# Modulated residual block with depthwise convolution, pooling, retention and feed-forward parts

A Trainium2 kernel in raw Bass, and a series of changes to it. Each change is traced through the code, then its result is given.

The kernel keeps the activations on chip and runs one instruction stream per engine; the streams are ordered against one another by counting semaphores. TensorE multiplies split high and low operands into four PSUM banks; ScalarE, VectorE and GpSimd copy, normalise and combine the results, and most readers free their bank through `left`. In the convolution part, VectorE sums 31 taps for chunks 0 and 2 to 5 and 25 taps for chunks 6 and 7, accumulating in `ps_bc` and `ps_stat`, while GpSimd takes chunk 1 and the other six taps of chunks 6 and 7. `tap_done` and `pool_tap` count those steps. Eight matmuls with `ones` then add the chunks of `cv_acc` into `bank[0]`, and VectorE centers `cv_acc` with that sum once `mean_done` is 1.

## The inputs

The reference program's inputs, by name, type and shape:

~~~text
x: float32 [1, 512, 1024]
c: float32 [1, 1024]
ctx: float32 [1, 256, 1024]
c_ctx: float32 [1024]
norm_g: float32 [2, 1024]
w_mod: float32 [2, 1024, 3072]
b_mod: float32 [2, 3072]
cv_w_in: float32 [1, 1024, 3072]
cv_dw: float32 [1, 31, 1024]
cv_db: float32 [1, 1024]
cv_ln_g: float32 [1, 1024]
cv_ln_b: float32 [1, 1024]
cv_w_out: float32 [1, 1024, 1024]
pl_w_in: float32 [1, 1024, 2048]
pl_w_grp: float32 [1, 4, 256, 256]
pl_scale: float32 [1, 1024]
pl_w_out: float32 [1, 1024, 1024]
ml_w_in: float32 [0, 1024, 1728]
ml_q_norm: float32 [0, 384]
ml_kv_norm: float32 [0, 256]
ml_w_uq: float32 [0, 384, 1536]
ml_w_ukv: float32 [0, 256, 2048]
ml_nope_norm: float32 [0, 2, 128]
ml_rope_norm: float32 [0, 2, 64]
ml_w_out: float32 [0, 1024, 1024]
ch_w_in: float32 [0, 1024, 3072]
ch_ln_g: float32 [0, 1024]
ch_ln_b: float32 [0, 1024]
ch_w_s: float32 [0, 8, 128, 128]
ch_b_s: float32 [0, 128, 8]
ch_w_out: float32 [0, 1024, 1024]
c_2: float32 [1, 1024]
w_ada_2: float32 [2, 1024, 6144]
b_ada_2: float32 [2, 6144]
norm_mix_g_2: float32 [2, 1024]
norm_ffn_g_2: float32 [2, 1024]
w_fourier_out_2: float32 [1, 1024, 1024]
w_ret_in_2: float32 [1, 1024, 6144]
w_ret_out_2: float32 [1, 2048, 1024]
w_ffn_in_2: float32 [2, 1024, 5632]
w_ffn_out_2: float32 [2, 2816, 1024]
final_norm_g_2: float32 [1024]
w_ada_final_2: float32 [1024, 2048]
b_ada_final_2: float32 [2048]
~~~

## The kernel

This version passes the check below. Parts that the changes do not touch are left out, as marked.

~~~python
from contextlib import ExitStack
import numpy as np
import concourse.bass as bass
from concourse import mybir
F32 = mybir.dt.float32
F32R = mybir.dt.float32r
ALU = mybir.AluOpType
ACT = mybir.ActivationFunctionType
P = 128
T = 512
D = 1024
DC = D // P
EPS = 1e-6
TAPS = 31
HALO = TAPS // 2
ROW = T + 2 * HALO
WINDOWS = (2, 4, 8, 16)
PAD = WINDOWS[-1] // 2
GROUPS = 4
GD = D // GROUPS
HEADS = 4
DK = D // HEADS
DV = 2 * DK
FF = -(-8 * D // (3 * 256)) * 256
FC = FF // P
PARTS = (8, 8, FC - 16)
SLOTS = 4
UNIT = 1024
MOD_COLS = 20 * DC
MOD_GROUPS = MOD_COLS // 4
MOD_1 = 12
V_C = 0
V_BIAS = V_C + 2 * DC
V_GAIN = V_BIAS + MOD_COLS
V_DW = V_GAIN + 7 * DC
V_DB = V_DW + TAPS * DC
V_LNG = V_DB + DC
V_LNB = V_LNG + DC
V_POOL = V_LNB + DC
V_COLS = V_POOL + DC
DVE_CHUNKS = ((0,), (2, 3), (4, 5), (6, 7))
POOL_TAPS = 6
ACT_TAPS = 13
BUSY = {"std": 1, "norm": 2, "conv": 6, "squares": 3, "layer norm": 4, "first norm": 4}
SHIFT = [3 * DC * n for n in range(7)]
G_START, G_AB, G_GATE, G_WAIT = 4, 4, 2, 2
W_FIRST = G_START + G_AB + G_GATE
G_SUMS = W_FIRST + G_WAIT
SECOND = [g for g in range(G_START) if g % 2] + [W_FIRST]
def product_of(c, m):
    return m - 1 if c == 1 else TAPS - 1 + (c - 6) * (POOL_TAPS - 1) + m - 1
def sums_before(c, m):
    n = product_of(c, m) - 2
    if n < TAPS - 1:
        return n + 2
    return TAPS + (n - (TAPS - 1)) // (POOL_TAPS - 1) + 1 + (n - (TAPS - 1)) + 1
def place_count(g):
    return sum((n in SECOND) == (g in SECOND) for n in range(g))
def place_before(g):
    return max((n + 1 for n in range(g) if (n in SECOND) == (g in SECOND)), default=None)
def starts(parts):
    at, found = 0, {}
    for name, n in parts:
        found[name] = at
        at += n
    return found, at
def head_order(of):
    out = []
    for h in range(HEADS):
        out += [of("qk", h), of("v", h), of("sc", h)]
        if h:
            out.append(of("ro", h - 1))
        out += [of("g", h), of("av", h)] if h < HEADS - 1 else [of("av", h), of("g", h)]
    return out + [of("ro", HEADS - 1)]
def both_ffn(layer, n_in, n_out):
    return [x for p, n in enumerate(PARTS)
            for x in ((f"in{layer}{p}", n_in(n)), (f"out{layer}{p}", n_out))]
# ... lines 78 to 88 left out
UH, RH = U0["qk2"] - U0["qk1"], R0["qk2"] - R0["qk1"]
# ... lines 90 to 94 left out
ZH = Z0["q2"] - Z0["q1"]
# ... lines 96 to 99 left out
ZRH = ZR0["q2"] - ZR0["q1"]
STATS = ["n0", "cv", "n1", "n2", "n3", "n4"] + [f"h{h}" for h in range(HEADS)] + ["n5", "n6"]
ST = {name: i for i, name in enumerate(STATS)}
# ... lines 103 to 105 left out
def build_program(nc, t):
    with ExitStack() as ctx:
        sem = lambda name: ctx.enter_context(nc.semaphore(name))
        sb = lambda name, shape, dt=F32: ctx.enter_context(nc.sbuf_tensor(name, shape, dt))
# ... lines 110 to 134 left out
        def phase(*parts):
            with ExitStack() as s:
                return [s.enter_context(nc.sbuf_tensor(n, shape, dt)) for n, shape, dt in parts]
# ... lines 138 to 158 left out
        ps = lambda name: ctx.enter_context(nc.psum_tensor(name, [P, T], F32))
# ... lines 160 to 189 left out
        def wait_unit(eng, name, n, i=0, per=SLOTS):
            eng.wait_ge(unit_used, per * i + (U0[name] + n + 1))
        def wait_left(eng, name, n, i=0, per=SLOTS):
            eng.wait_ge(left[n % SLOTS], (per // SLOTS) * i + ((R0[name] + n) // SLOTS + 1))
        def at(buf, i):
            return buf[:, i, :] if isinstance(i, int) else buf[:, bass.ds(i, 1), :].rearrange("p a n -> p (a n)")
        block = ctx.enter_context(nc.Block())
        @block.sync
        def _(sp):
            def four(name, a, first, width=UNIT, i=0, per_u=SLOTS, per_a=SLOTS, fresh=False):
                for s in range(SLOTS):
                    if not fresh:
                        sp.wait_ge(lo_done, per_u * i + (U0[name] + s + 1 - SLOTS))
                    src = a[bass.ds(per_a * i + (first + s), 1)].rearrange("a p n -> p (a n)")
                    sp.dma_start(w_raw[:, s, 0:width], src).then_inc(raw_in[s], 16)
            def later(name, n):
                U0[f"{name}+{n}"] = U0[name] + SLOTS * n
                return f"{name}+{n}"
            def mods(g, i=0, per=1):
                if g > G_SUMS:
                    sp.wait_ge(msum_step, DC * per * i + DC * (g - G_SUMS))
                elif place_before(g):
                    sp.wait_ge(mrow_done, per * i + place_before(g))
                for s in range(SLOTS):
                    src = t["w_mods"][bass.ds(SLOTS * per * i + (SLOTS * g + s), 1)].rearrange("a p n -> p (a n)")
                    sp.dma_start(mods_place(g)[:, s, :], src).then_inc(mods_in[g in SECOND][s], 16)
            sp.dma_start(vec[:], t["vectors"]).then_inc(vec_in, 16)
            mods(0)
            mods(1)
# ... lines 219 to 231 left out
            g += G_GATE
            sp.wait_ge(lo_done, U0["cv_out"])
            mods(g)
            mods(g + 1)
# ... lines 236 to 282 left out
            def mask_load(h):
                sp.dma_start(mask[:], t["decay"][bass.ds(h, 1)].rearrange("a p n -> p (a n)")).then_inc(mask_in, 16)
            sp.wait_ge(zl_ready, Z0["f02"] + PARTS[2])
            sp.dma_start(rot[:], t["rotary"]).then_inc(rot_in, 16)
# ... lines 287 to 304 left out
        def _(pool):
# ... lines 306 to 315 left out
            def lo_part(u, s):
                pool.wait_ge(hi_done, u + 1)
                pool.tensor_tensor(w_lo[:, s, :], w_raw[:, s, :], w_hi[:, s, :].bitcast(F32),
                                   ALU.subtract).then_inc(lo_done, 1)
# ... lines 320 to 323 left out
            pool.memset(rows[:, :, 0:HALO], 0.0)
            pool.memset(rows[:, :, HALO + T:ROW], 0.0).then_inc(halo_ready, 1)
            def y_and_lo_parts(i, k):
                for q in range(2):
# ... lines 328 to 333 left out
                    pool.tensor_tensor(cv_y[:, at_y:at_y + T], cv_g[:, 2 * q, :], cv_g[:, 2 * q + 1, :],
                                       ALU.mult).then_inc(y_ready, 1)
                    if i:
                        for m in range(2):
                            tap(k + 2 * q + m)
                lo_part(SLOTS * i + 7, 3)
            def tap(k):
                product = (sq, diag)[(k - 1) % 2]
                if k < ACT_TAPS:
                    pool.wait_ge(pool_tap, k)
                    pool.tensor_scalar(product[:], cv_y[:, ROW + k:ROW + k + T],
                                       vec[:, V_DW + DC * k + 1:V_DW + DC * k + 2], None,
                                       ALU.mult).then_inc(product_ready, 1)
                pool.wait_ge(product_ready, k)
                if k >= ACT_TAPS:
                    pool.wait_ge(pool_tap, k)
                pool.tensor_tensor(cv_acc[:, 1, :], cv_acc[:, 1, :], product[:], ALU.add).then_inc(pool_tap, 1)
            y_and_lo_parts(0, 0)
            pool.wait_ge(y_ready, 2)
            pool.tensor_scalar(cv_acc[:, 1, :], cv_y[:, ROW:ROW + T], vec[:, V_DW + 1:V_DW + 2],
                               vec[:, V_DB + 1:V_DB + 2], ALU.mult, ALU.add).then_inc(pool_tap, 1)
            for i in range(1, 4):
                y_and_lo_parts(i, 4 * i - 3)
# ... lines 357 to 362 left out
            for k in range(ACT_TAPS + 8, TAPS):
                tap(k)
            pool.wait_ge(tap_done, 2 * TAPS)
            steps = TAPS
            for c in (6, 7):
                part = cv_y[:, (c - 6) * ROW:(c - 6) * ROW + T]
                pool.wait_ge(pool_tap, TAPS)
                pool.wait_ge(y_ready, c + 1)
                pool.tensor_scalar(part, cv_y[:, c * ROW:c * ROW + T], vec[:, V_DW + c:V_DW + c + 1], None,
                                   ALU.mult).then_inc(pool_tap, 1)
                for m in range(1, POOL_TAPS):
                    steps += 1
                    n = product_of(c, m)
                    pool.wait_ge(product_ready, n + 1)
                    pool.wait_ge(pool_tap, steps)
                    pool.tensor_tensor(part, part, (sq, diag)[n % 2][:], ALU.add).then_inc(pool_tap, 1)
                steps += 1
            first = U0["cv_out"]
# ... lines 381 to 384 left out
        def _(act):
            def refill(name, s, i=0, per=SLOTS):
                u = U0[name] + s + SLOTS
                if u >= N_UNITS:
                    return
                act.wait_ge(raw_in[u % SLOTS], 16 * (per // SLOTS) * i + 16 * (u // SLOTS + 1))
                act.wait_ge(unit_used, per * i + (u + 1 - SLOTS))
                act.activation(w_hi[:, u % SLOTS, :], w_raw[:, u % SLOTS, :], ACT.Copy).then_inc(hi_done, 1)
            def mods(g):
                mcol(g - 1)
                act.wait_ge(mrow_done, g + 1)
                act.activation(mrow[:], ps_mrow[:], ACT.Copy).then_inc(mrow_copied, 1)
            def mcol(g):
                act.wait_ge(mcol_done, g + 1)
                if isinstance(g, int):
                    dst = mraw[:, 4 * g:4 * g + 4]
                else:
                    act.wait_ge(const_ready, 1)
                    dst = mraw[:, bass.ds(4 * g, 4)]
                act.activation(dst, ps_mcol[:, 0:4], ACT.Copy).then_inc(mcol_copied, 1)
            def square(stat, c, src, i=0, per=0):
                if SS0[stat] + c:
                    act.wait_ge(sum_step, per * i + (SS0[stat] + c))
                if c == 0 and ST[stat]:
                    act.wait_ge(stat_done, i + ST[stat])
                act.activation(sq[:], src, ACT.Square).then_inc(sq_ready, 1)
            def load_table(function):
                act.activation(spare[:], eps[:], function)
            def std(stat, n):
                act.wait_ge(stat_done, stat + 1)
                act.wait_ge(const_ready, 1)
                act.activation(stdev[:], ps_stat[:, 0:4], ACT.Sqrt, bias=eps[:], scale=1.0 / n).then_inc(std_ready, 1)
            def norm(n):
                for c in range(DC):
                    act.wait_ge(m_ready, DC * n + c + 1)
                    act.activation(h_hi[:, c, :], m_buf[:, c % 2, :], ACT.Identity,
                                   bias=mod[:, SHIFT[n] + c:SHIFT[n] + c + 1]).then_inc(hh_ready, 1)
            def hi(dst, q):
                act.activation(dst, z_buf[:, q, :], ACT.Copy).then_inc(zh_ready, 1)
# ... lines 424 to 437 left out
            act.activation(c_2[:], vec[:, V_C + DC:V_C + 2 * DC], ACT.Silu)
            act.activation(c_pad[:, :, 0], vec[:, V_C:V_C + DC], ACT.Silu).then_inc(c_ready, 1)
            act.wait_ge(mrow_done, 1)
            act.activation(mrow[:], ps_mrow[:], ACT.Copy).then_inc(mrow_copied, 1)
# ... lines 442 to 474 left out
            def products(k, n, c=1):
                for m in range(k, k + n):
                    act.wait_ge(pool_tap, sums_before(c, m))
                    if (c, m) == (1, ACT_TAPS):
                        act.wait_ge(product_ready, ACT_TAPS - 1)
                    act.activation((sq, diag)[product_of(c, m) % 2][:], cv_y[:, c * ROW + m:c * ROW + m + T], ACT.Copy,
                                   scale=vec[:, V_DW + DC * m + c:V_DW + DC * m + c + 1]).then_inc(product_ready, 1)
            for j in range(DC):
                wait_unit(act, "cv_g", j)
# ... lines 484 to 506 left out
            for c in range(DC):
                act.wait_ge(centered, c + 1)
                if c >= 2:
                    act.wait_ge(pair_sum, c // 2)
                act.activation((sq, ssum)[c % 2][:], cv_acc[:, c, :], ACT.Square).then_inc(sq_ready, 1)
            std(ST["cv"], D)
            load_table(ACT.Silu)
            for c in range(DC + 1):
                if c < DC:
                    act.wait_ge(scaled, c + 1)
                    act.activation(cv_acc[:, c, :], cv_acc[:, c, :], ACT.Silu, bias=vec[:, V_LNB + c:V_LNB + c + 1],
                                   scale=vec[:, V_LNG + c:V_LNG + c + 1]).then_inc(ln_silu, 1)
                if c:
                    act.wait_ge(z_ready, ZR0["cv"] + c)
# ... lines 521 to 615 left out
            def gate_silu(name, s, h=0):
                wait_unit(act, name, s, h, UH)
                act.activation(sg[:, s, :], bank[s][:], ACT.Silu).then_inc(left[s], 1)
                refill(name, s, h, UH)
            def copy_result(h):
                for j in range(4):
                    act.wait_ge(tile_done, 8 * h + (TD_HEAD + 4 + j + 1))
                    act.activation(yh[:, j, :], bank[j][:], ACT.Copy).then_inc(left[j], 1)
            def head_squares(h):
                for j in range(4):
                    act.wait_ge(centered, 4 * h + (DC + j + 1))
                    square("h0", j, yh[:, j, :], h, SS0["h1"] - SS0["h0"])
# ... lines 628 to 683 left out
        def _(v):
            steps = {"mod": 0}
            def add_bias(a, n):
                v.wait_ge(mcol_copied, -(-(a + n) // 4))
                v.tensor_tensor(mod[:, a:a + n], mraw[:, a:a + n], vec[:, V_BIAS + a:V_BIAS + a + n],
                                ALU.add).then_inc(mod_step, 1)
                steps["mod"] += 1
            def prepare(n):
                add_bias(SHIFT[n], 2 * DC)
                v.wait_ge(mod_step, steps["mod"])
                v.scalar_tensor_tensor(aff[:], mod[:, SHIFT[n] + DC:SHIFT[n] + 2 * DC], 1.0,
                                       vec[:, V_GAIN + n * DC:V_GAIN + (n + 1) * DC], ALU.add,
                                       ALU.mult).then_inc(mod_step, 1)
                steps["mod"] += 1
            def gate(n, j):
                c = SHIFT[n] + 2 * DC + j
                return mod[:, c:c + 1]
            def add_square(stat, c, i=0, per=0, per_sq=0):
                v.wait_ge(sq_ready, per_sq * i + (SQ0[stat] + c + 1))
                if SS0[stat] + c:
                    v.wait_ge(sum_step, per * i + (SS0[stat] + c))
                if c == 0:
                    v.tensor_copy(ssum[:], sq[:]).then_inc(sum_step, 1)
                else:
                    v.tensor_tensor(ssum[:], ssum[:], sq[:], ALU.add).then_inc(sum_step, 1)
            def spread(stat):
                v.wait_ge(std_ready, stat + 1)
                v.reciprocal(rstd[:], stdev[:]).then_inc(rstd_ready, 1)
                v.wait_ge(rstd_ready, stat + 1)
                for j in range(4):
                    v.tensor_scalar(diag[:, j * P:(j + 1) * P], ident[:], rstd[:, j:j + 1], None,
                                    ALU.mult).then_inc(diag_ready, 1)
            def norm(n, stat, lo=True):
                if n == 0:
# ... lines 718 to 724 left out
                for c in range(DC + 1):
                    if c < DC:
                        if c >= 2:
                            v.wait_ge(hl_ready if lo else out_ready, (DC * n if lo else 0) + c - 1)
                        v.scalar_tensor_tensor(m_buf[:, c % 2, :], x[:, c, :], aff[:, c:c + 1], ps_bc[:],
                                               ALU.mult, ALU.mult).then_inc(m_ready, 1)
                    if c and lo:
                        v.wait_ge(hh_ready, DC * n + c)
                        v.scalar_tensor_tensor(h_lo[:, c - 1, :], m_buf[:, (c - 1) % 2, :],
                                               mod[:, SHIFT[n] + c - 1:SHIFT[n] + c],
                                               h_hi[:, c - 1, :].bitcast(F32), ALU.add,
                                               ALU.subtract).then_inc(hl_ready, 1)
            def sum_mods(g, i=0):
                steps0 = DC * (g - G_SUMS)
                v.wait_ge(mcol_done, i + g)
                for k in range(DC):
                    part = mods_ring[:, k // 2, (k % 2) * T:(k % 2 + 1) * T]
                    if k % 2 == 0:
                        v.wait_ge(mods_in[0][k // 2], 16 * i + (16 * place_count(g) + 16))
                    if k == 0:
                        v.tensor_scalar(mrow[:], part, c_2[:, 0:1], None, ALU.mult).then_inc(msum_step, 1)
                    else:
                        v.wait_ge(msum_step, DC * i + (steps0 + k))
                        v.scalar_tensor_tensor(mrow[:], part, c_2[:, k:k + 1], mrow[:], ALU.mult,
                                               ALU.add).then_inc(msum_step, 1)
            def z_free(z, i=0, per=0):
                if not isinstance(i, int) or per * i + z >= 2:
                    v.wait_ge(zl_ready, per * i + (z - 1))
            def lo(dst, hi, z, q, i=0, per=0):
                v.wait_ge(zh_ready, per * i + (z + 1))
                v.tensor_tensor(dst, z_buf[:, q, :], hi, ALU.subtract).then_inc(zl_ready, 1)
            def out(name, n, stat, per_unit=1, g=None):
                for j in range(DC):
                    if g is not None and j % SLOTS == 0:
                        sum_mods(g + j // SLOTS)
                    wait_unit(v, name, j // per_unit)
                    v.scalar_tensor_tensor(x[:, j, :], bank[j % SLOTS][:], gate(n, j), x[:, j, :],
                                           ALU.mult, ALU.add).then_inc(left[j % SLOTS], 1)
                    if stat is not None and j < DC - 1:
                        add_square(stat, j)
            for c in range(DC - 1):
                add_square("n0", c)
            norm(0, 0)
            done = 0
            for chunks in DVE_CHUNKS:
                first = POOL_TAPS if chunks == (6, 7) else 0
                pieces = [(c, 0, T) for c in chunks] if len(chunks) > 1 else [(chunks[0], a, T // 2) for a in (0, T // 2)]
                v.wait_ge(y_ready, chunks[-1] + 1)
                acc = lambda q, n: (ps_bc, ps_stat)[q][:, 0:n]
                for q, (c, a, n) in enumerate(pieces):
                    at_y, weight = c * ROW + a + first, V_DW + DC * first + c
                    if done:
                        v.wait_ge(tap_done, done - 1 + q)
                    v.tensor_scalar(acc(q, n), cv_y[:, at_y:at_y + n], vec[:, weight:weight + 1],
                                    vec[:, V_DB + c:V_DB + c + 1],
                                    ALU.mult, ALU.add).then_inc(tap_done, 1)
                last = TAPS - 1 if chunks != DVE_CHUNKS[-1] else TAPS
                with v.Fori(first + 1, last) as k:
                    for q, (c, a, n) in enumerate(pieces):
                        v.wait_ge(tap_done, len(pieces) * k + (done + q + 1 - len(pieces) * (first + 1)))
                        v.scalar_tensor_tensor(acc(q, n), cv_y[:, bass.ds(k + (c * ROW + a), n)],
                                               vec[:, bass.ds(DC * k + (V_DW + c), 1)], acc(q, n),
                                               ALU.mult, ALU.add).then_inc(tap_done, 1)
                if last < TAPS:
                    for q, (c, a, n) in enumerate(pieces):
                        at_y, weight = c * ROW + a + last, V_DW + DC * last + c
                        v.wait_ge(tap_done, done + len(pieces) * (last - first - 1) + q + 1)
                        v.scalar_tensor_tensor(cv_acc[:, c, a:a + n], cv_y[:, at_y:at_y + n],
                                               vec[:, weight:weight + 1], acc(q, n),
                                               ALU.mult, ALU.add).then_inc(tap_done, 1)
                done += len(pieces) * (TAPS - first)
            for q, c in enumerate(DVE_CHUNKS[-1]):
                v.wait_ge(tap_done, done + q - 1)
                v.wait_ge(pool_tap, TAPS + (q + 1) * POOL_TAPS)
                v.tensor_tensor(cv_acc[:, c, :], acc(q, T), cv_y[:, q * ROW:q * ROW + T], ALU.add).then_inc(tap_done, 1)
            add_bias(SHIFT[0] + 2 * DC, DC)
            v.wait_ge(mean_done, 1)
            for c in range(DC + 1):
                if c < DC:
                    v.scalar_tensor_tensor(cv_acc[:, c, :], bank[0][:], -1.0 / D, cv_acc[:, c, :],
                                           ALU.mult, ALU.add).then_inc(centered, 1)
                if c >= 2 and c % 2 == 0:
                    v.wait_ge(sq_ready, SQ0["cv"] + c)
                    if c > 2:
                        v.wait_ge(sq_used, c // 2 - 1)
                    v.tensor_tensor(diag[:], sq[:], ssum[:], ALU.add).then_inc(pair_sum, 1)
            spread(ST["cv"])
            v.wait_ge(bc_done, ST["cv"] + 1)
            for c in range(DC + 2):
                if c < DC:
                    v.tensor_tensor(cv_acc[:, c, :], cv_acc[:, c, :], ps_bc[:], ALU.mult).then_inc(scaled, 1)
                if 1 <= c <= DC:
                    n = c - 1
                    v.wait_ge(ln_silu, n + 1)
                    z_free(Z0["cv"] + n)
                    v.tensor_tensor(z_buf[:, n % 2, :], cv_acc[:, n, :], cv_g[:, n, :], ALU.mult).then_inc(z_ready, 1)
                if c >= 2:
                    n = c - 2
                    lo(f_lo[:, n, :], f_hi[:, n, :].bitcast(F32), Z0["cv"] + n, n % 2)
            v.wait_ge(mod_step, steps["mod"])
            g = G_SUMS
            out("cv_out", 0, "n1", g=g)
            g += 2
            norm(1, ST["n1"])
            v.memset(pl_v[:], 0.0).then_inc(win_step, 1)
            ws = 1
            add_bias(SHIFT[1] + 2 * DC, DC)
            v.wait_ge(cnt_in, 16)
            for j in range(DC):
                if j % SLOTS == 0:
                    sum_mods(g)
                    g += 1
                w = WINDOWS[j // 2]
                wait_left(v, "pl_v", j)
                src, span, length = pl_v[:, j % 2, :], 1, T + 2 * PAD
                while span < w:
                    length -= span
                    dst = pl_s[:, span.bit_length() % 2, :]
                    v.tensor_tensor(dst[:, 0:length], src[:, 0:length], src[:, span:span + length],
                                    ALU.add).then_inc(win_step, 1)
                    ws += 1
                    v.wait_ge(win_step, ws)
                    src, span = dst, 2 * span
                first = PAD - w // 2
                z_free(Z0["pv"] + j)
                v.tensor_tensor(z_buf[:, j % 2, :], src[:, first:first + T], pl_cnt[:, j // 2, :],
                                ALU.mult).then_inc(win_step, 1)
                ws += 1
                v.wait_ge(win_step, ws)
# ... lines 854 to 859 left out
            for j in range(DC + 1):
                if j < DC:
                    wait_unit(v, "pl_grp", j // 2)
                    wait_left(v, "pl_g", j)
                    z_free(Z0["pg"] + j)
                    v.scalar_tensor_tensor(z_buf[:, j % 2, :], bank[j % SLOTS][:], vec[:, V_POOL + j:V_POOL + j + 1],
                                           pl_g[:, j, :], ALU.mult, ALU.mult).then_inc(left[j % SLOTS], 1)
                if j:
                    n = j - 1
# ... lines 869 to 881 left out
            for k in range(GROUPS):
# ... lines 883 to 889 left out
                v.scalar_tensor_tensor(z_buf[:, 0, :], bank[bv][:], sign[:, 0:1], s_buf[:, 0, :], ALU.mult,
                                       ALU.add).then_inc(z_ready, 1)
                z_free(Z0["fr"] + 2 * k + 1)
                v.scalar_tensor_tensor(z_buf[:, 1, :], bank[bv][:], sign[:, 1:2], s_buf[:, 0, :], ALU.mult,
                                       ALU.add).then_inc(left[bv], 1)
                wait_left(v, "fr_2", 3 * k + 2)
                v.tensor_copy(z_buf[0:1, 1, :], bank[bn][0:1, :]).then_inc(left[bn], 1)
# ... lines 897 to 905 left out
            def ffn(layer, n, stat, g=None):
                for p, chunks in enumerate(PARTS):
                    name, z0 = f"in{layer}{p}", Z0[f"f{layer}{p}"]
                    with v.Fori(0, chunks // 2) as i:
                        if g is not None:
                            sum_mods(g, i)
                        for q in range(2):
# ... lines 913 to 915 left out
                            v.tensor_tensor(z_buf[:, q, :], bank[2 * q + 1][:], s_buf[:, q, :],
                                            ALU.mult).then_inc(left[2 * q + 1], 1)
                            lo(at(f_lo, 2 * i + q), at(f_hi, 2 * i + q).bitcast(F32), z0 + q, q, i, 2)
                    if g is not None:
# ... lines 920 to 929 left out
            SSH = SS0["h1"] - SS0["h0"]
            def rotary(half, h, n):
# ... lines 932 to 935 left out
                wait_unit(v, f"qk{n}", 2 * half + 1, h, UH)
                wait_left_own = lambda b: v.wait_ge(left[b], (RH // SLOTS) * h + (R0[f"qk{n}"] // SLOTS + 1))
                if not (n == 0 and half == 0):
                    v.wait_ge(z_ready, ZRH * h + zr_before(n, half))
                v.tensor_tensor(m_buf[:, 0, :], b0[:], rot[:, 0, :], ALU.mult).then_inc(rot_step, 1)
                v.tensor_tensor(m_buf[:, 1, :], b1[:], rot[:, 1, :], ALU.mult).then_inc(rot_step, 1)
                v.wait_ge(rot_step, 4 * h + (steps0 + 2))
                z_free(z0, h, ZH)
                v.tensor_tensor(z_buf[:, 0, :], m_buf[:, 0, :], m_buf[:, 1, :], ALU.subtract).then_inc(z_ready, 1)
                v.wait_ge(z_ready, ZRH * h + (zr + 1))
                v.tensor_tensor(m_buf[:, 0, :], b0[:], rot[:, 1, :], ALU.mult).then_inc(left[2 * half], 1)
                v.tensor_tensor(m_buf[:, 1, :], b1[:], rot[:, 0, :], ALU.mult).then_inc(left[2 * half + 1], 1)
                wait_left_own(2 * half)
                wait_left_own(2 * half + 1)
                z_free(z0 + 1, h, ZH)
                v.tensor_tensor(z_buf[:, 1, :], m_buf[:, 0, :], m_buf[:, 1, :], ALU.add).then_inc(z_ready, 1)
                for q in range(2):
                    lo(qk_lo[:, 2 * half + q, :], qk_hi[:, 2 * half + q, :].bitcast(F32), z0 + q, q, h, ZH)
            def zr_before(n, half):
                if n == 0:
                    return ZR0["qk0"] + 2
                return ZR0["q1"] if half == 0 else ZR0["k1"]
            def head_rest(h, n):
# ... lines 959 to 963 left out
                for j in range(5):
                    if j < 4:
                        v.wait_ge(tile_done, 8 * h + (TD_HEAD + 8 * n + j + 1))
                        z_free(Z0[f"p{n}"] + j, h, ZH)
                        v.tensor_tensor(z_buf[:, j % 2, :], bank[j][:], mask[:, (3 - j) * P:(3 - j) * P + T],
                                        ALU.mult).then_inc(left[j], 1)
                    if j:
                        m = j - 1
                        lo(f_lo[:, 4 + m, :], f_hi[:, 4 + m, :].bitcast(F32), Z0[f"p{n}"] + m, m % 2, h, ZH)
                if n:
                    for j in range(DC):
                        wait_unit(v, f"ro{n - 1}", j // 2, h, UH)
                        v.scalar_tensor_tensor(x[:, j, :], bank[j % SLOTS][:], gate(4, j), x[:, j, :],
                                               ALU.mult, ALU.add).then_inc(left[j % SLOTS], 1)
            def head_sum(h):
                ss = SS0["h0m"]
                for j in range(4):
                    wait_left(v, f"av{h}", j) if isinstance(h, int) else wait_left(v, "av0", j, h, RH)
                v.wait_ge(sum_step, SSH * h + ss)
                v.tensor_tensor(ssum[:], yh[:, 0, :], yh[:, 1, :], ALU.add).then_inc(sum_step, 1)
                for j in (2, 3):
                    v.wait_ge(sum_step, SSH * h + (ss + j - 1))
                    v.tensor_tensor(ssum[:], ssum[:], yh[:, j, :], ALU.add).then_inc(sum_step, 1)
            def head_center(h):
                v.wait_ge(mean_done, h + 2)
                for j in range(4):
                    v.scalar_tensor_tensor(yh[:, j, :], ps_bc[:], -1.0 / DV, yh[:, j, :],
                                           ALU.mult, ALU.add).then_inc(centered, 1)
                for j in range(3):
                    add_square("h0", j, h, SSH, 4)
            def head_result(h, i, z0):
                for j in range(4):
                    if isinstance(h, int):
                        wait_left(v, f"g{h}", j)
                    v.tensor_tensor(yh[:, j, :], yh[:, j, :], sg[:, j, :], ALU.mult).then_inc(scaled, 1)
                v.wait_ge(bc_done, h + (ST["h0"] + 1))
                for j in range(5):
                    if j < 4:
                        v.wait_ge(scaled, 4 * h + (DC + j + 1))
                        z_free(z0 + j, i, ZH)
                        v.tensor_tensor(z_buf[:, j % 2, :], yh[:, j, :], ps_bc[:], ALU.mult).then_inc(z_ready, 1)
                    if j:
                        m = j - 1
# ... lines 1007 to 1030 left out
        def _(pe):
            def three(out, w_h, w_l, m_h, m_l, start, stop):
                pe.matmul(out, w_h, m_h, start=start, stop=False)
                pe.matmul(out, w_h, m_l, start=False, stop=False)
                return pe.matmul(out, w_l, m_h, start=False, stop=stop)
            def bank_ready(name, n, i=0, per=SLOTS):
                before = (R0[name] + n) // SLOTS
                if not isinstance(i, int) or before:
                    pe.wait_ge(left[n % SLOTS], (per // SLOTS) * i + before)
            def unit_ready(name, n, i=0, per=SLOTS):
                pe.wait_ge(lo_done, per * i + (U0[name] + n + 1))
            def tile(s, k, a_hi, a_lo, chunks, offset=0):
                w = slice((offset + k) * P, (offset + k + 1) * P)
                return three(bank[s][:], w_hi[:, s, w], w_lo[:, s, w], a_hi[:, k, :], a_lo[:, k, :],
                             k == 0, k == chunks - 1)
            def four_tiles(name, first, a_hi, a_lo, chunks=DC, i=0, ready=None, together=SLOTS):
                done = chunks // 2 if ready else 0
                for s0 in range(0, SLOTS, together):
# ... lines 1049 to 1064 left out
            def h_part(n):
                return lambda k: pe.wait_ge(hl_ready, DC * n + k + 1)
            def z_part(name):
                return lambda k: pe.wait_ge(zl_ready, Z0[name] + k + 1)
            def mrow_sums(g, i=0, per=1):
                for s in range(SLOTS):
# ... lines 1071 to 1080 left out
            def mcol(g, i=0, per=1):
                if g < G_SUMS:
                    pe.wait_ge(mrow_copied, per * i + (g + 1))
                else:
                    pe.wait_ge(msum_step, DC * per * i + DC * (g + 1 - G_SUMS))
                if g:
                    pe.wait_ge(mcol_copied, per * i + g)
                for j in range(4):
                    last = pe.matmul(ps_mcol[:, j:j + 1], mrow[:, j * P:(j + 1) * P], ones[:, 0:1],
                                     start=True, stop=True)
                last.then_inc(mcol_done, 1)
            def mods(g, i=0, per=1):
                mcol(g - 1, i, per)
                mrow_sums(g, i, per)
            def keep_busy(n):
                for _ in range(n):
                    pe.matmul(ps_mrow[:], ones[:], vec[:, 0:T], start=True, stop=True)
            def columns(src, start, stop):
                for j in range(4):
                    last = pe.matmul(ps_stat[:, j:j + 1], src[:, j * P:(j + 1) * P], ones[:, 0:1],
                                     start=start and j == 0, stop=stop and j == 3)
                return last
            def stat(name, i=0, per=0, per_sq=0):
                n = 4 if name[0] == "h" else DC
                pe.wait_ge(sum_step, per * i + (SS0[name] + n - 1))
                columns(ssum, True, False)
                pe.wait_ge(sq_ready, per_sq * i + (SQ0[name] + n))
                columns(sq, False, True).then_inc(stat_done, 1)
                if name[0] == "n" and name != "n0":
                    keep_busy(BUSY["std"])
            def spread(s):
                for j in range(4):
                    pe.wait_ge(diag_ready, 4 * s + (j + 1))
                    last = pe.matmul(ps_bc[:, j * P:(j + 1) * P], ones[:], diag[:, j * P:(j + 1) * P],
                                     start=True, stop=True)
                last.then_inc(bc_done, 1)
            def mean(n):
                pe.wait_ge(sum_step, n)
                pe.matmul(ps_bc[:], ones[:], ssum[:], start=True, stop=True).then_inc(mean_done, 1)
            def out(name, a_hi, a_lo, ready, g, together=SLOTS):
                four_tiles(name, 0, a_hi, a_lo, ready=ready, together=together)
                mcol(g)
                four_tiles(name, SLOTS, a_hi, a_lo)
                mcol(g + 1)
            pe.wait_ge(c_ready, 1)
            pe.wait_ge(const_ready, 1)
            mrow_sums(0)
            for g in range(1, G_START):
                mods(g)
                if g == 2:
                    stat("n0")
            spread(ST["n0"])
            mcol(G_START - 1)
            keep_busy(BUSY["first norm"])
            g = G_START
            four_tiles("cv_ab", 0, h_hi, h_lo, ready=h_part(0), together=2)
            mrow_sums(g)
            with pe.Fori(1, 4) as i:
                four_tiles("cv_ab", 0, h_hi, h_lo, i=i)
                mods(g + 1, i - 1)
            g += G_AB
            for b in range(2):
                four_tiles("cv_g", SLOTS * b, h_hi, h_lo)
                mods(g)
                g += 1
            assert g + G_WAIT == MOD_1
            mods(g)
            mods(g + 1)
            g += G_WAIT
            mcol(g - 1)
            pe.wait_ge(tap_done, 6 * TAPS)
            bank_ready("cv_out", 0)
            for c in (0, 2, 3, 4, 5, 1, 6, 7):
                if c == 1:
                    pe.wait_ge(pool_tap, TAPS)
                if c == 6:
                    keep_busy(BUSY["conv"])
                if c >= 6:
                    pe.wait_ge(tap_done, 6 * TAPS + 2 * (TAPS - POOL_TAPS) + c - 5)
                last = pe.matmul(bank[0][:], ones[:], cv_acc[:, c, :], start=c == 0, stop=c == DC - 1)
            last.then_inc(mean_done, 1)
            keep_busy(BUSY["squares"])
            for c in range(DC // 2):
                pe.wait_ge(pair_sum, c + 1)
                columns(diag, c == 0, c == DC // 2 - 1).then_inc(stat_done if c == DC // 2 - 1 else sq_used, 1)
                keep_busy(1)
            spread(ST["cv"])
            keep_busy(BUSY["layer norm"])
            out("cv_out", f_hi, f_lo, z_part("cv"), g)
            g += 2
            stat("n1")
            spread(ST["n1"])
            keep_busy(BUSY["norm"])
            for name in ("pl_v", "pl_g"):
                for b in range(2):
                    four_tiles(name, SLOTS * b, h_hi, h_lo, ready=h_part(1) if (name, b) == ("pl_v", 0) else None)
                    mcol(g)
                    g += 1
            for k in range(GROUPS):
                unit_ready("pl_grp", k)
                for d in range(2):
                    bank_ready("pl_grp", 2 * k + d)
                    for c in range(2):
                        w = slice(c * GD + d * P, c * GD + (d + 1) * P)
                        pe.wait_ge(zl_ready, Z0["pv"] + 2 * k + c + 1)
                        last = three(bank[(2 * k + d) % SLOTS][:], w_hi[:, k, w], w_lo[:, k, w],
                                     f_hi[:, 2 * k + c, :], f_lo[:, 2 * k + c, :], c == 0, c == 1)
                last.then_inc(unit_used, 1)
            out("pl_out", h_hi, h_lo, z_part("pg"), g, together=2)
            g += 2
            stat("n2")
            spread(ST["n2"])
            keep_busy(BUSY["norm"])
            pe.wait_ge(fr_const_lo, 1)
            for k in range(DC):
                pe.wait_ge(hl_ready, DC * 2 + k + 1)
                gg, c = k % 4 // 2, k % 2
                for tok in range(4):
                    if k % 4 == 0:
                        bank_ready("fr_1", k + tok)
                    cols = slice(tok * P, (tok + 1) * P)
                    last = three(bank[tok][:, gg * GD:(gg + 1) * GD], h_hi[:, k, cols], h_lo[:, k, cols],
                                 fr_hi[:, c, :], fr_lo[:, c, :], c == 0, c == 1)
                    if k % 4 == 3:
                        last.then_inc(tile_done, 1)
# ... lines 1206 to 1209 left out
            for k in range(GROUPS):
# ... lines 1211 to 1213 left out
                for part in range(3):
                    n = 3 * k + part
                    bank_ready("fr_2", n)
                    rows = bank[n % SLOTS][0:1, :] if part == 1 else bank[n % SLOTS][:]
                    c = k * GD + (0, P, P)[part]
# ... lines 1219 to 1259 left out
            SSH = SS0["h1"] - SS0["h0"]
            def qk_units(h, units):
                for s in units:
                    unit_ready("qk1", s, h, UH)
                    bank_ready("qk1", s, h, RH)
                    for k in range(DC):
                        last = tile(s, k, h_hi, h_lo, DC)
                    last.then_inc(unit_used, 1)
# ... lines 1268 to 1292 left out
                def share(u, d, k):
                    w = slice((4 * d + k) * P, (4 * d + k + 1) * P)
                    return three(bank[(2 * u + d) % SLOTS][:], w_hi[:, u, w], w_lo[:, u, w], f_hi[:, k, :],
                                 f_lo[:, k, :], k == 0, k == 3)
# ... lines 1297 to 1315 left out
            def gate(h, n, units=range(SLOTS)):
                for s in units:
                    unit_ready(f"g{n}", s, h, UH)
                    bank_ready(f"g{n}", s, h, RH)
                    for k in range(DC):
                        last = tile(s, k, h_hi, h_lo, DC)
                    last.then_inc(unit_used, 1)
            def result(h, n):
                pe.wait_ge(zl_ready, ZH * h + (Z0[f"p{n}"] + 4))
                for j in range(4):
                    bank_ready(f"av{n}", j, h, RH)
                    cols = slice(j * P, (j + 1) * P)
                    for s in range(4):
                        last = three(bank[j][:], v_hi[:, s, cols], v_lo[:, s, cols], f_hi[:, 4 + s, :],
                                     f_lo[:, 4 + s, :], s == 0, s == 3)
                    last.then_inc(tile_done, 1)
# ... lines 1332 to 1361 left out
TD_HEAD = 8 + 3 * GROUPS - 2
def tiles_of(w):
    k, n = w.shape
    return w.reshape(k // P, P, n // P, P).transpose(2, 1, 0, 3).reshape(n // P, P, k)
def columns(v):
    return v.reshape(-1, P).T
# ... lines 1368 to 1431 left out
def kernel(**inputs):
    import concourse.bacc as bacc
    from concourse.bass_utils import run_bass_kernel_spmd
    arrays = {n: np.ascontiguousarray(v) for n, v in layout({k: np.asarray(v) for k, v in inputs.items()}).items()}
    arrays.update(tables())
    nc = bacc.Bacc("TRN2", target_bir_lowering=False, num_devices=1)
    t = {n: nc.dram_tensor(n + "_in", v.shape, F32, kind="ExternalInput").ap() for n, v in arrays.items()}
    t["y_t"] = nc.dram_tensor("y_t", (P, DC, T), F32, kind="ExternalOutput").ap()
    build_program(nc, t)
    y = run_bass_kernel_spmd(nc, [{n + "_in": v for n, v in arrays.items()}], core_ids=[0]).results[0]["y_t"]
    return np.ascontiguousarray(y.transpose(1, 0, 2).reshape(D, T).T[None])
~~~

## The check

Each version is built for the chip and then run in the instruction-level simulator with its race detector on. The run must end, and the outputs must be finite and agree with the reference within bounds. A version can fail by a data race (a PSUM bank conflict among them), a semaphore race, a deadlock, NaN or inf, wrong values, a read of memory that it has not written, or a refusal by the build. The simulator fills memory that was never written with NaN and refuses most reads of bytes that still belong to an earlier tile.

## Change 1, to the kernel above

~~~diff
--- before.py
+++ after.py
@@ -770,38 +770,27 @@
                 first = POOL_TAPS if chunks == (6, 7) else 0
                 pieces = [(c, 0, T) for c in chunks] if len(chunks) > 1 else [(chunks[0], a, T // 2) for a in (0, T // 2)]
                 v.wait_ge(y_ready, chunks[-1] + 1)
-                acc = lambda q, n: (ps_bc, ps_stat)[q][:, 0:n]
-                for q, (c, a, n) in enumerate(pieces):
+                for c, a, n in pieces:
                     at_y, weight = c * ROW + a + first, V_DW + DC * first + c
-                    if done:
-                        v.wait_ge(tap_done, done - 1 + q)
-                    v.tensor_scalar(acc(q, n), cv_y[:, at_y:at_y + n], vec[:, weight:weight + 1],
+                    v.tensor_scalar(cv_acc[:, c, a:a + n], cv_y[:, at_y:at_y + n], vec[:, weight:weight + 1],
                                     vec[:, V_DB + c:V_DB + c + 1],
                                     ALU.mult, ALU.add).then_inc(tap_done, 1)
-                last = TAPS - 1 if chunks != DVE_CHUNKS[-1] else TAPS
-                with v.Fori(first + 1, last) as k:
+                with v.Fori(first + 1, TAPS) as k:
                     for q, (c, a, n) in enumerate(pieces):
                         v.wait_ge(tap_done, len(pieces) * k + (done + q + 1 - len(pieces) * (first + 1)))
-                        v.scalar_tensor_tensor(acc(q, n), cv_y[:, bass.ds(k + (c * ROW + a), n)],
-                                               vec[:, bass.ds(DC * k + (V_DW + c), 1)], acc(q, n),
-                                               ALU.mult, ALU.add).then_inc(tap_done, 1)
-                if last < TAPS:
-                    for q, (c, a, n) in enumerate(pieces):
-                        at_y, weight = c * ROW + a + last, V_DW + DC * last + c
-                        v.wait_ge(tap_done, done + len(pieces) * (last - first - 1) + q + 1)
-                        v.scalar_tensor_tensor(cv_acc[:, c, a:a + n], cv_y[:, at_y:at_y + n],
-                                               vec[:, weight:weight + 1], acc(q, n),
+                        v.scalar_tensor_tensor(cv_acc[:, c, a:a + n], cv_y[:, bass.ds(k + (c * ROW + a), n)],
+                                               vec[:, bass.ds(DC * k + (V_DW + c), 1)], cv_acc[:, c, a:a + n],
                                                ALU.mult, ALU.add).then_inc(tap_done, 1)
                 done += len(pieces) * (TAPS - first)
             for q, c in enumerate(DVE_CHUNKS[-1]):
                 v.wait_ge(tap_done, done + q - 1)
                 v.wait_ge(pool_tap, TAPS + (q + 1) * POOL_TAPS)
-                v.tensor_tensor(cv_acc[:, c, :], acc(q, T), cv_y[:, q * ROW:q * ROW + T], ALU.add).then_inc(tap_done, 1)
+                v.tensor_tensor(cv_acc[:, c, :], cv_acc[:, c, :], cv_y[:, q * ROW:q * ROW + T], ALU.add).then_inc(tap_done, 1)
             add_bias(SHIFT[0] + 2 * DC, DC)
             v.wait_ge(mean_done, 1)
             for c in range(DC + 1):
                 if c < DC:
-                    v.scalar_tensor_tensor(cv_acc[:, c, :], bank[0][:], -1.0 / D, cv_acc[:, c, :],
+                    v.scalar_tensor_tensor(cv_acc[:, c, :], ps_bc[:], -1.0 / D, cv_acc[:, c, :],
                                            ALU.mult, ALU.add).then_inc(centered, 1)
                 if c >= 2 and c % 2 == 0:
                     v.wait_ge(sq_ready, SQ0["cv"] + c)
@@ -1149,7 +1138,6 @@
             g += G_WAIT
             mcol(g - 1)
             pe.wait_ge(tap_done, 6 * TAPS)
-            bank_ready("cv_out", 0)
             for c in (0, 2, 3, 4, 5, 1, 6, 7):
                 if c == 1:
                     pe.wait_ge(pool_tap, TAPS)
@@ -1157,7 +1145,7 @@
                     keep_busy(BUSY["conv"])
                 if c >= 6:
                     pe.wait_ge(tap_done, 6 * TAPS + 2 * (TAPS - POOL_TAPS) + c - 5)
-                last = pe.matmul(bank[0][:], ones[:], cv_acc[:, c, :], start=c == 0, stop=c == DC - 1)
+                last = pe.matmul(ps_bc[:], ones[:], cv_acc[:, c, :], start=c == 0, stop=c == DC - 1)
             last.then_inc(mean_done, 1)
             keep_busy(BUSY["squares"])
             for c in range(DC // 2):
~~~

The change keeps the VectorE tap sums in `cv_acc` instead of `ps_bc` and `ps_stat`, takes the mean through `ps_bc`, and drops `bank_ready("cv_out", 0)`. Two things are to be checked: whether each `tap_done` wait covers the write of the `cv_acc` piece read next, and whether every earlier reader of `ps_bc` has finished before the mean matmuls write it.

The first three groups have two pieces of 31 taps, 62 `tap_done` increments each; the group `(6, 7)` makes 2 × 25 = 50, so `done` ends at 236. At trip `k = first + 1` the wait asks for `done + q + 1`, the number of the `tensor_scalar` that began piece `q`, and each further trip raises it by two, to that piece's previous write. VectorE's queue is strict FIFO, as the Trainium skill's PSUM page states, so each target covers its own piece. The final additions wait for 235 and 236, the last tap writes of chunks 6 and 7.

`norm(0, 0)` reads `ps_bc` eight times, each read raising `m_ready`. Its step `c = 8` waits for `hh_ready` 8, which ScalarE raises only behind `m_ready` 8, so all eight reads are complete before VectorE's first tap. TensorE waits for `tap_done` 186 before the first mean matmul, hence behind those reads. These matmuls no longer touch `bank[0]`, so the dropped wait guards nothing for them, and the centering reads `ps_bc` behind `mean_done` 1. The next writer of `ps_bc`, `spread(ST["cv"])`, waits for `diag_ready`, which goes back through `std_ready`, `stat_done` and `pair_sum` to the square that waits for `centered` 8, so it comes after all eight centering reads.

Verdict: it passes the check.

Result: the version passed the check.

## Change 2, to the kernel above

~~~diff
--- before.py
+++ after.py
@@ -796,7 +796,7 @@
             for q, c in enumerate(DVE_CHUNKS[-1]):
                 v.wait_ge(tap_done, done + q - 1)
                 v.wait_ge(pool_tap, TAPS + (q + 1) * POOL_TAPS)
-                v.tensor_tensor(cv_acc[:, c, :], acc(q, T), cv_y[:, q * ROW:q * ROW + T], ALU.add).then_inc(tap_done, 1)
+                v.tensor_tensor(cv_acc[:, c, :], cv_acc[:, c, :], cv_y[:, q * ROW:q * ROW + T], ALU.add).then_inc(tap_done, 1)
             add_bias(SHIFT[0] + 2 * DC, DC)
             v.wait_ge(mean_done, 1)
             for c in range(DC + 1):
~~~

The change makes the final addition for chunks 6 and 7 read `cv_acc[:, c, :]` instead of `acc(q, T)`. Two things are to be checked: whether `cv_acc[:, c, :]` holds the VectorE tap sum of chunks 6 and 7 when that addition reads it, and whether the wait for `done + q - 1` on `tap_done` covers the last write of the operand.

For `(6, 7)` the loop sets `first` to 6 and `last` to `TAPS`, 31. The opening `tensor_scalar` and the 24 trips `k` = 7 to 30 all write `acc(q, n)`, which is `ps_bc` for chunk 6 and `ps_stat` for chunk 7. The step that carries a sum into `cv_acc` stands under `if last < TAPS`, and 31 < 31 is false. So the 25 taps and the bias from `V_DB` lie in the two PSUM tiles when the addition begins. `cv_acc[:, c, :]` holds what stood there before the taps, not their sum.

`done` is 236, so the waits ask for 235 and 236, which are the last writes of `ps_bc` and `ps_stat`. They cover the tap sums, but the addition no longer reads those tiles. It adds GpSimd's six taps, complete at `pool_tap` 37 and 43, to the old contents.

Chunks 6 and 7, 256 of the 1024 channels, enter the mean matmuls without 25 of their 31 taps, and the layer norm spreads the error to all channels.

Verdict: it gives wrong values.

Result: the version gave wrong values.

~~~text
output 0 (1, 512, 1024): relative error 7.631e-01 (under 2e-2 is asked for); farthest at (0, 128, 751): -15.941756248474121 for 43.58599090576172
~~~

## Change 3, on top of change 1

~~~diff
--- before.py
+++ after.py
@@ -1145,7 +1145,7 @@
                     keep_busy(BUSY["conv"])
                 if c >= 6:
                     pe.wait_ge(tap_done, 6 * TAPS + 2 * (TAPS - POOL_TAPS) + c - 5)
-                last = pe.matmul(ps_bc[:], ones[:], cv_acc[:, c, :], start=c == 0, stop=c == DC - 1)
+                last = pe.matmul(bank[0][:], ones[:], cv_acc[:, c, :], start=c == 0, stop=c == DC - 1)
             last.then_inc(mean_done, 1)
             keep_busy(BUSY["squares"])
             for c in range(DC // 2):
~~~

The change sends the eight mean matmuls to `bank[0]` instead of `ps_bc` and leaves the rest as it was. Two things are to be checked: whether the last reader of the earlier contents of `bank[0]` has finished before the first of these matmuls, and whether the tile that the centering step reads holds the sums counted by `mean_done`.

In the version it starts from, the mean matmuls stand behind `mcol(g - 1)` and the wait for `tap_done` 186, with no wait on `left[0]`. The earlier contents of `bank[0]` are a `cv_g` result, whose unit ScalarE awaits with `wait_unit(act, "cv_g", j)`. The lines that place ScalarE's last read of it are left out, so the printed code does not settle this order. The value of the mean depends on which tile carries the sums.

The eight matmuls, `start` at chunk 0 and `stop` at chunk 7, now form the sum over 1024 channels in `bank[0]`, and `last.then_inc(mean_done, 1)` counts that tile. VectorE waits for `mean_done` 1 and then reads `ps_bc[:]` with the factor `-1.0 / D`. Its taps accumulate in `cv_acc`, so they put nothing into `ps_bc` either. `spread(ST["n0"])` had filled `ps_bc` with the reciprocal deviations of the first norm, which `norm(0, 0)` consumed.

The semaphore reports one tile and the reader takes the other. All eight chunks are centered with a value that is not their mean, so the squares, the deviation and the normalised output are wrong.

Verdict: it gives wrong values.

Result: the version gave wrong values.

~~~text
output 0 (1, 512, 1024): relative error 4.466e-02 (under 2e-2 is asked for); farthest at (0, 493, 650): -9.312328338623047 for -4.269874095916748
~~~
